# A change to a kernel

A Trainium2 kernel in raw Bass. Each change is traced through the code before it is run; then its result is given, and at the end why.

## The inputs

From the reference program:

~~~python
D_MODEL = 1024
BATCH = 1
SEQ = 512
DEPTH = 2
DEC_BATCH = 8
DEC_SEQ = 4
PAST_LEN = 4096
PAGE_SIZE = 128
D_FF = 2816
ML_HEADS = 4
ML_DK = 128
ML_DV = D_MODEL // ML_HEADS
GLA_HEADS = 4
GLA_DK = 128
GLA_DV = D_MODEL // GLA_HEADS
GLA_RANK = 16
GLA_TAU = 16.0
LRU_WIDTH = D_MODEL
LRU_BLOCKS = 8
LRU_BW = LRU_WIDTH // LRU_BLOCKS
LRU_C = 8.0
CONV_W = 4
CHUNK = 64
N_BRANCH = 3
EPS = 1e-6
ML_QK = ML_HEADS * ML_DK
GLA_QK = GLA_HEADS * GLA_DK
SPLITS = (ML_QK, ML_QK, D_MODEL, D_MODEL, 2 * ML_HEADS, GLA_QK, GLA_QK, D_MODEL, D_MODEL, GLA_RANK, LRU_WIDTH, LRU_WIDTH, N_BRANCH * D_MODEL)
D_IN = ML_QK * 2 + D_MODEL * 2 + 2 * ML_HEADS + GLA_QK * 2 + D_MODEL * 2 + GLA_RANK + LRU_WIDTH * 2 + N_BRANCH * D_MODEL
kernel_name = 'hybrid_mlstm_gla_rglru_macaron_step'
F32 = jnp.float32
~~~

The reference program's inputs, by name, type and shape:

~~~text
x_prompt: float32 [1, 512, 1024]
x_sample: float32 [8, 4, 1024]
state_mlstm_C: float32 [2, 8, 4, 256, 128]
state_mlstm_n: float32 [2, 8, 4, 128]
state_mlstm_m: float32 [2, 8, 4]
state_gla_S: float32 [2, 8, 4, 128, 256]
state_lru_h: float32 [2, 8, 1024]
state_lru_conv: float32 [2, 8, 3, 1024]
norm_ffn1: float32 [2, 1024]
w_ffn1_in: float32 [2, 1024, 5632]
w_ffn1_out: float32 [2, 2816, 1024]
norm_mix: float32 [2, 1024]
w_in: float32 [2, 1024, 11288]
b_ml_if: float32 [2, 8]
g_ml_norm: float32 [2, 1024]
w_gla_lr2: float32 [2, 16, 512]
b_gla_gate: float32 [2, 512]
g_gla_norm: float32 [2, 1024]
w_conv: float32 [2, 4, 1024]
b_conv: float32 [2, 1024]
w_lru_a: float32 [2, 8, 128, 128]
b_lru_a: float32 [2, 1024]
w_lru_i: float32 [2, 8, 128, 128]
b_lru_i: float32 [2, 1024]
lru_lambda: float32 [2, 1024]
w_out: float32 [2, 1024, 1024]
norm_ffn2: float32 [2, 1024]
w_ffn2_in: float32 [2, 1024, 5632]
w_ffn2_out: float32 [2, 2816, 1024]
norm_final: float32 [1024]
~~~

## The kernel

This version passes the check below. Parts that the changes do not touch are left out, as marked.

~~~python
from contextlib import ExitStack
import concourse.bass as bass
from concourse import mybir
F32 = mybir.dt.float32
F32R = mybir.dt.float32r
I32 = mybir.dt.int32
ALU = mybir.AluOpType
ACT = mybir.ActivationFunctionType
ds = bass.ds
P = 128
D = 1024
KT = D // P
DEPTH = 2
T = 512
SEQS, TS = 8, 4
NS = SEQS * TS
N = T + NS
HALF = N // 2
FF = 2816
HEADS = 4
DK = 128
DV = D // HEADS
C = 128
NC = T // C
EPS = 1e-6
NEG = -1e30
LEVELS = [64, 32, 16, 8, 4, 2, 1]
NL = len(LEVELS)
NLS = 2
# ... lines 30 to 43 left out
LAYER_BLOCKS = BLK_FFN2 + FFN_BLOCKS
# ... lines 45 to 47 left out
LAYER_TILES = TILE_FFN2 + FFN_TILES
V_MIX, V_FFN2, V_NEXT, V_GML, V_GGLA = 0, 8, 16, 24, 32
V_CONV, V_BCONV, V_BA, V_BI, V_LAM, V_BGLA = 40, 72, 80, 88, 96, 104
# ... lines 51 to 55 left out
def spread(ap, dim, n):
    shape = list(ap.shape)
    shape[dim] = n
    return ap.broadcast_to(shape)
class Chain:
    def __init__(self, eng, sem, ready):
        self.eng, self.sem, self.ready, self.n = eng, sem, ready, 0
        self.spare = eng.alloc_register(f"{sem.name}_spare")
        eng.reg_mov(self.spare, 1)
    def hold(self):
        self.eng.reg_alu(self.spare, self.spare, 1, ALU.max)
# ... lines 67 to 72 left out
    def link(self, ins):
        self.n += 1
        ins.then_inc(self.sem, 1)
        self.eng.wait_ge(self.sem, self.n)
CONST_LOADS = 10
def trunk(nc, x_T, w_up1, w_down1, w_mix, w_gates, w_o, w_up2, w_down2, vec, b_if, w_lr2, w_ra, w_ri, consts, level_masks,
          m0, c0, n0, s0, h0, conv0, o_y, o_pc, o_pm, o_ps, o_ph, o_pconv,
          o_sc, o_sn, o_sm, o_ss, o_sh, o_sconv, rows_dram):
    with ExitStack() as ctx:
        def sb(name, shape, dt=F32, where=ctx):
            return where.enter_context(nc.sbuf_tensor(name, shape, dt))
        def sem(name):
            return ctx.enter_context(nc.semaphore(name))
# ... lines 86 to 92 left out
        V = sb("vectors", [P, V_ALL])
        ones = sb("ones", [P, P])
        ident = sb("ident", [P, P])
        eps_t = sb("eps_t", [P, 1])
# ... lines 97 to 114 left out
        t8 = sb("t8", [P, SEQS])
# ... lines 116 to 125 left out
        heads = ExitStack()
# ... lines 127 to 129 left out
        heads = ExitStack()
        qT = sb("qT", [P, N], where=heads)
        kT = sb("kT", [P, N], where=heads)
        qs = sb("qs", [P, N], where=heads)
        val = sb("val", [P, NC + 1, DV + P], where=heads)
        seven = sb("seven", [P, NL, N], where=heads)
        wS = sb("wS", [P, N], where=heads)
        Kw = sb("Kw", [P, NC, P], where=heads)
        Kts = sb("Kts", [NS, P], where=heads)
        Kws = sb("Kws", [NS, SEQS, P], where=heads)
# ... lines 140 to 146 stand in the diff
        cols = sb("cols", [P, 8], where=heads)
        lr2 = sb("lr2", [P, P], where=heads)
        heads.close()
        lru = ExitStack()
        mh = sb("mh", [P, KT, N], F32R, lru)
# ... lines 152 to 158 stand in the diff
        tt = sb("tt", [P, N], where=lru)
        hseq = sb("hseq", [P, 2, N], where=lru)
# ... lines 161 to 173 left out
        Q = psum("mix", [P, 4, 512])
# ... lines 175 to 179 left out
        tile_free = sem("tile_free")
# ... lines 181 to 190 left out
        gate_in = sem("gate_in")
# ... lines 192 to 198 stand in the diff
        init_done = sem("init_done")
        a_rows = sem("a_rows_loaded")
# ... lines 201 to 215 stand in the diff
        l_act = sem("l_act")
# ... lines 217 to 220 left out
        RB, SI, EM, Ex = seven[:, 0:4, :], seven[:, 4, :], seven[:, 5, :], seven[:, 6, :]
        glr = xg[64:80, :]
        kh, bc, eb = sq, acc, sd
        def halves(ap):
            return ap.rearrange("p (a b) -> p a b", a=2)
        def banks(p):
            return p[:, :, 0:HALF]
# ... lines 228 to 313 left out
        def _(pe):
# ... lines 315 to 368 left out
            def value_tiles(t, j):
                for which, starts in enumerate(([c * C for c in range(NC)], [N - C])):
                    pe.wait_ge(tile_free, t + which + 1)
# ... lines 372 to 378 left out
                    mm.then_inc(tile_done, 1)
            def pair_block(n, t, j, after_first=None):
                block_ready(n)
                tile(t, 0, KT, 2 * P, 0, weights=(wh[:, j], wl[:, j]))
                if after_first:
                    after_first()
                tile(t + 1, 1, KT, 2 * P, P, weights=(wh[:, j], wl[:, j]))
            def gate_block(L):
# ... lines 387 to 391 left out
                for c in range(NC + 1):
                    tok = c * C if c < NC else N - C
                    mm = pe.matmul(Q[:, 2, c:c + 1], acc[:, tok:tok + C], ones[:, 0:1], start=True, stop=True)
                mm.then_inc(norm_sum, 1)
            def sample_states(b_, v, out_col, lhs_of):
                for s_ in range(SEQS):
                    mm = pe.matmul(Q[:, b_, out_col + s_ * TS:out_col + (s_ + 1) * TS], lhs_of(s_, v),
# ... lines 399 to 407 stand in the diff
                for h in range(2):
                    mm = pe.matmul(Q[:, b_ + h, 0:HALF], ones[:], src[:, h * HALF:(h + 1) * HALF], start=True, stop=True)
                mm.then_inc(done, 1)
            def mlstm_head(L, i):
# ... lines 412 to 414 left out
                pair_block(n, t, 0)
                block_ready(n + 1)
# ... lines 417 to 423 stand in the diff
                for c in range(NC):
                    sl = slice(c * C, (c + 1) * C)
                    pe.transpose(Q[:, 1, sl], kT[:, sl], ident[:])
                sm = slice(T, N)
                pe.matmul(Q[0:NS, 2, 0:NS], kT[:, sm], qT[:, sm], start=True, stop=True)
                pe.transpose(Q[0:NS, 2, NS:NS + P], kT[:, sm], ident[:])
                for c in range(NC + 1):
                    m = C if c < NC else NS
# ... lines 432 to 478 stand in the diff
                mm.then_inc(b_z, 1)
# ... lines 480 to 524 stand in the diff
                        for c in range(NC):
                            sl = slice(c * C, (c + 1) * C)
                            pe.matmul(Q[:, v, sl], val[:, c, vs], wS[:, sl], start=True, stop=c == 0)
                            if c:
                                pe.matmul(Q[:, v, sl], Cst[:, c - 1, vs], qs[:, sl], start=False, stop=True)
                    pe.wait_ge(b_cs, B * 16 + 16)
                    for v in range(2):
                        pe.matmul(Q[:, 2, v * NS:(v + 1) * NS], val[0:NS, NC, v * P:(v + 1) * P], wS[0:NS, sm],
# ... lines 533 to 556 stand in the diff
                pair_block(n, t, s0_)
                gates(0)
# ... lines 559 to 584 left out
        def _(act):
# ... lines 586 to 596 left out
            def ln_1p_exp_neg_abs(dst, src, done):
                chain.link(act.activation(dst, src, ACT.Abs))
                chain.link(act.activation(dst, dst, ACT.Exp, scale=-1.0))
                act.activation(dst, dst, ACT.Ln, bias=one_t[0:dst.shape[0], :]).then_inc(done, 1)
# ... lines 601 to 604 left out
            for m in range(KT):
                if m:
                    act.wait_ge(acc_ready, m)
                act.activation(sq[:], x[:, m, :], ACT.Square).then_inc(sq_ready, 1)
            def norm_root(k, tokens_too=False):
# ... lines 610 to 612 left out
                act.activation(halves(sd[:]), banks(Q[:, 0:2]), ACT.Sqrt, bias=eps_t[:],
                               scale=1.0 / D).then_inc(sd_ready, 1)
            def tile_taken(t):
                act.wait_ge(tile_free, t + 3)
            def squares(t, m):
                tile_taken(t)
                act.activation(sq[:], x[:, m, :], ACT.Square).then_inc(sq_ready, 1)
# ... lines 620 to 633 left out
            def gate_tiles(t):
# ... lines 635 to 652 stand in the diff
                act.wait_ge(a_rows, B * 16 + 16)
                act.activation(SI, RB[:, 1, :], ACT.Exp)
                act.activation(EM, RB[:, 2, :], ACT.Exp).then_inc(a_si, 1)
                act.wait_ge(state_stored, stored)
                act.dma_start(CS[:], c0[L, i]).then_inc(a_cs, 16)
                act.dma_start(nS[:, 0, :], n0[L, i]).then_inc(a_cs, 16)
                act.wait_ge(a_exin, B + 1)
                for c in range(NC):
                    sl = slice(c * C, (c + 1) * C)
                    act.activation(Ex[:, sl], Ex[:, sl], ACT.Exp, bias=cols[:, c:c + 1])
                act.activation(Ex[0:NS, T:N], Ex[0:NS, T:N], ACT.Exp, bias=cols[0:NS, NC:NC + 1]).then_inc(a_ex, 1)
                gates = gate_tiles(t + 4)
# ... lines 665 to 686 stand in the diff
                act.wait_ge(b_diff, B + 1)
                inv = 1.0 / 16.0
                act.activation(seven[:, 0:NL - NLS, 0:T], seven[:, 0:NL - NLS, 0:T], ACT.Exp, scale=inv)
                act.activation(seven[:, NL - NLS:NL, :], seven[:, NL - NLS:NL, :], ACT.Exp, scale=inv)
                act.activation(eb[:], bc[:], ACT.Exp, scale=inv)
# ... lines 692 to 706 stand in the diff
                def gates(j):
# ... lines 708 to 711 left out
                    act.activation(halves(ii[:]), banks(Q[:, 2:4]), ACT.Sigmoid,
                                   bias=V[:, ds(g + V_BI, 1)]).then_inc(l_sig, 1)
# ... lines 714 to 716 left out
                    act.activation(tt[:], rr[:], ACT.Tanh, scale=nc8[:, ds(c, 1)]).then_inc(l_at, 1)
                    act.wait_ge(l_min, k + 1)
                    act.activation(tt[:], tt[:], ACT.Sqrt).then_inc(l_mult, 1)
# ... lines 720 to 729 left out
            with act.Fori(0, DEPTH) as L:
# ... lines 731 to 737 left out
                act.dma_start(o_pm[L], m_out[:, 0:1]).then_inc(state_stored, 16)
# ... lines 739 to 747 stand in the diff
                with act.Fori(0, KT // 4) as i:
                    act.dma_start(wra[:], w_ra[L, i]).then_inc(l_w, 16)
                    act.dma_start(wri[:], w_ri[L, i]).then_inc(l_w, 16)
# ... lines 751 to 762 left out
        def _(dve):
# ... lines 764 to 767 left out
            def tile_ready(t):
                dve.wait_ge(tile_done, t + 3)
            def take(t, slot, dst, scale=None):
# ... lines 771 to 775 left out
                ins.then_inc(tile_free, 1)
                dve.wait_ge(tile_free, t + 3)
            def prepare(m, g_col, n_sq):
# ... lines 779 to 782 left out
                tt_(acc[:], acc[:], sq[:], ALU.add).then_inc(acc_ready, 1)
                dve.wait_ge(acc_ready, n_sq + 1)
            def residual(t, slot, m, scale):
                tile_ready(t)
                stt(halves(x[:, m, :]), banks(pair[slot]), scale, halves(x[:, m, :]),
                    ALU.mult, ALU.add).then_inc(tile_free, 1)
# ... lines 789 to 825 left out
            for l in range(DEPTH):
                s_ = slice(l * KT, (l + 1) * KT)
                lam = V[:, l * V_COLS + V_LAM:l * V_COLS + V_LAM + KT]
                link(ts_(t8[:, 0:KT], lam, -1.0, 0.0, ALU.mult, ALU.max))
                link(tt_(t8[:, 0:KT], t8[:, 0:KT], c8[:, s_], ALU.add))
                link(ts_(c8[:, s_], t8[:, 0:KT], -8.0, None, ALU.mult))
# ... lines 832 to 839 stand in the diff
            dve.wait_ge(lru_done, 1)
# ... lines 841 to 844 left out
            def gate_rows(L):
# ... lines 846 to 850 left out
                tt_(halves(glr), g[64:80], rs2[64:80], ALU.mult).then_inc(tile_free, GATE_TILES)
                link(ts_(R[4], R[4], bif[:, ds(L, 1), 0], None, ALU.add))
                ts_(R[5], R[5], bif[:, ds(L, 1), 1], None, ALU.add).then_inc(gate_in, 1)
# ... lines 854 to 870 left out
                sv = [r[:, T:N].rearrange("p (s t) -> p s t", t=TS) for r in R]
                link(tt_(sv[1], sv[0], spread(m0_.unsqueeze(2), 2, TS), ALU.add))
# ... lines 873 to 885 stand in the diff
                if kind == "silu":
                    link(tt_(Gm[:, v, :], Gm[:, v, :], tg[:], ALU.mult))
                if kind == "branch":
                    link(stt(Gm[:, v, :], Gm[:, v, :], V[:, ds(g_col, 1)], tg[:], ALU.mult, ALU.mult))
            def states(c_, width, dec, b_of, up, done, base):
                dve.wait_ge(up, base + (c_ + 1))
                src = Q[:, b_of(c_), 0:width]
                if c_ == 0:
                    ins = dve.tensor_copy(Cst[:, 0, 0:width], src)
                else:
# ... lines 896 to 922 stand in the diff
                chain.restart()
                take(t, 0, qT[:])
# ... lines 925 to 928 left out
                link(tt_(Ex[:, 0:T].rearrange("p (c t) -> p c t", c=NC),
# ... lines 930 to 937 stand in the diff
                dve.wait_ge(a_ex, B + 1)
# ... lines 939 to 941 left out
                link(tt_(Kw[:], Q[:, 1, :].rearrange("p (c t) -> p c t", c=NC),
                         spread(exv[:, :, C - 1:C], 2, P), ALU.mult))
# ... lines 944 to 982 stand in the diff
                chain.restart()
                dve.wait_ge(b_z, B + 1)
                z, l_, la = seven[:, 0, :], seven[:, 1, :], seven[:, 2, :]
                ts_(halves(z), banks(Q[:, 0:2]), V[:, ds(L * V_COLS + i + V_BGLA, 1)], None,
                    ALU.add).then_inc(b_zin, 1)
# ... lines 988 to 990 left out
                for l in range(NL):
# ... lines 992 to 997 left out
                    ins = tt_(ev[:, :, 0, :], mid, bv[:, :, 0, :], ALU.subtract)
# ... lines 999 to 1004 left out
                take(t, 0, qT[:], DK ** -0.5)
# ... lines 1006 to 1011 stand in the diff
                    for a, src in ((1, qT), (0, kT)):
                        sv = src[:, 0:m_].rearrange("p (n a h) -> p n a h", a=2, h=h_)
# ... lines 1014 to 1023 stand in the diff
                    ring(r)
                    av = wS[:, 0:T].rearrange("p (c t) -> p c t", c=NC)
                    src = Q[:, r % 4, :].rearrange("p (c t) -> p c t", c=NC)
                    if r == 0:
                        ins = tt_(av, src, spread(ident[:].unsqueeze(1), 1, NC), ALU.mult)
                    else:
                        chain.hold()
# ... lines 1031 to 1042 stand in the diff
                As = wS[0:NS, T:N]
                link(tt_(As, Q[0:NS, 1, 0:NS], ident[0:NS, 0:NS], ALU.mult))
                for e in range(NLS):
# ... lines 1046 to 1063 stand in the diff
                chain.restart()
                def at(j):
                    return i * 4 + (2 * j2 + j)
                def take_x(j):
# ... lines 1068 to 1071 left out
                    tt_(lxs[:, j, :, 3:3 + TS],
                        pair[j][:, 1, T - HALF:HALF].rearrange("p (s t) -> p s t", t=TS),
                        rstd[:, T:N].rearrange("p (s t) -> p s t", t=TS), ALU.mult).then_inc(tile_free, 1)
# ... lines 1075 to 1087 stand in the diff
                    ins.then_inc(l_xc, 1)
                    dve.tensor_copy(pcv[:, at(j), :], lxp[:, j, T:T + 3])
                    dve.tensor_copy(scv[:, at(j), :, :], lxs[:, j, :, TS:TS + 3])
                def recur(j):
                    k = pr * 2 + j
# ... lines 1093 to 1099 stand in the diff
                    starts = slice(T, N, TS)
                    link(tt_(t8[:], aa[:, starts], h0t[:, at(j), :], ALU.mult))
# ... lines 1102 to 1106 left out
                def take_y(v):
                    take(t + 2 + v, v, lyg[:, v, :])
# ... lines 1109 to 1116 stand in the diff
                for v in range(2):
# ... lines 1118 to 1125 left out
                dve.memset(t8[:], 0.0).then_inc(lru_done, 1)
                dve.wait_ge(lru_done, pr + 2)
            with dve.Fori(0, DEPTH) as L:
# ... lines 1129 to 1131 left out
                gate_rows(L)
# ... lines 1133 to 1143 stand in the diff
                    lru_pair(L, i, 0)
# ... lines 1145 to 1155 left out
            for m in range(KT):
                g = (DEPTH - 1) * V_COLS + V_NEXT + m
                stt(x[:, m, :], x[:, m, :], V[:, g:g + 1], rstd[:], ALU.mult, ALU.mult).then_inc(y_ready, 1)
# ... lines 1159 to 1163 left out
    xs = np.concatenate([a["x_prompt"][0], a["x_sample"].reshape(NS, D)])
# ... lines 1165 to 1171 left out
        first = 0
# ... lines 1173 to 1200 left out
    conv = a["w_conv"].reshape(DEPTH, 4 * D)
# ... lines 1202 to 1263 left out
~~~

## The check

Each version is built for the chip and then run in the instruction-level simulator with its race detector on. The run must end, and the outputs must be finite and agree with the reference within bounds. A version can fail by a data race, a semaphore race, a deadlock, NaN or inf, wrong values, a read of memory that it has not written, or a refusal by the build. The simulator fills memory that was never written with NaN and refuses most reads of bytes that still belong to an earlier tile. The race detector takes semaphore waits and drains, with what follows from them, as order. Queue order serves between TensorE's matmuls and transposes, except in the row-tile case below; on another engine it does not order a compute instruction's write after an earlier compute instruction's read, whatever the distance. It also counts as data races, when nothing orders them, two engines on one PSUM bank and 32-partition quadrant, reads included; two matmuls from different row tiles of one tiling mode into one bank and quadrant; and two Pool instructions in which different Q7 cores both read or both write the same 16 partitions, the cores being counted from each operand's start partition. A wait on an engine's compute instruction covers its earlier compute instructions. Most reads of SBUF or PSUM bytes last written under another tensor's name are refused, padding included.

## Change 1, to the kernel above

~~~diff
--- before.py
+++ after.py
@@ -140,7 +140,8 @@
         Cst = sb("Cst", [P, NC, DV + P], where=heads)
         CS = sb("CS", [P, SEQS, DV], where=heads)
         nS = sb("nS", [P, 2, SEQS], where=heads)
-        nB = sb("nB", [P, SEQS, P], where=heads)
+        qn = sb("qn", [P, NS], where=heads)
+        hsq = sb("hsq", [P, 2, N], where=heads)
         Hh = sb("Hh", [P, 2, N], where=heads)
         Gm = sb("Gm", [P, 2, N], where=heads)
         tg = sb("tg", [P, N], where=heads)
@@ -152,7 +153,7 @@
         ml = sb("ml", [P, KT, N], F32R, lru)
         lxp = sb("lxp", [P, 2, T + 3], where=lru)
         lxs = sb("lxs", [P, 2, SEQS, TS + 3], where=lru)
-        xc = sb("xc", [P, N], where=lru)
+        xc = sb("xc", [P, 2, N], where=lru)
         rr = sb("rr", [P, N], where=lru)
         ii = sb("ii", [P, N], where=lru)
         aa = sb("aa", [P, N], where=lru)
@@ -192,7 +193,9 @@
         gate_ln = sem("gate_ln")
         rows_ready = sem("rows_ready")
         rows_stored = sem("rows_stored")
-        head_done = sem("head_done")
+        root_done = sem("root_done")
+        head_samples = sem("head_samples")
+        heads_done = sem("heads_done")
         state_stored = sem("state_stored")
         gate_act = sem("gate_act")
         dve_chain, act_chain, pool_chain = sem("dve_chain"), sem("act_chain"), sem("pool_chain")
@@ -201,15 +204,14 @@
         a_cs = sem("a_state_loaded")
         a_si, a_exin, a_ex = sem("a_si"), sem("a_exp_in"), sem("a_exp")
         a_scores, a_kw, a_u, a_c = sem("a_scores"), sem("a_weights"), sem("a_update"), sem("a_state")
-        a_out, a_h, a_us, a_csd = sem("a_out"), sem("a_h"), sem("a_sample_update"), sem("a_sample_state")
+        a_den, a_out, a_h, a_us = sem("a_denominator"), sem("a_out"), sem("a_h"), sem("a_sample_update")
         a_mean, a_hc, a_sq, a_sqs = sem("a_mean"), sem("a_centred"), sem("a_squares"), sem("a_square_sum")
-        a_var, a_sd = sem("a_var"), sem("a_sd")
+        a_var = sem("a_var")
         b_lr, b_cs = sem("b_lr_loaded"), sem("b_state_loaded")
         b_z, b_zin, b_ln, b_diff, b_exp = sem("b_z"), sem("b_z_in"), sem("b_ln"), sem("b_diff"), sem("b_exp")
         b_fac, b_ring, b_took = sem("b_factors"), sem("b_ring_full"), sem("b_ring_took")
         b_u, b_c, b_out, b_h = sem("b_update"), sem("b_state"), sem("b_out"), sem("b_h")
-        b_us, b_csd, b_sq, b_sqs = sem("b_sample_update"), sem("b_sample_state"), sem("b_squares"), sem("b_square_sum")
-        b_var, b_sd = sem("b_var"), sem("b_sd")
+        b_us, b_sq, b_sqs, b_var = sem("b_sample_update"), sem("b_squares"), sem("b_square_sum"), sem("b_var")
         l_vec, l_w = sem("l_vectors_loaded"), sem("l_weights_loaded")
         l_xc, l_ri, l_sig, l_at, l_min, l_mult = (sem("l_conv"), sem("l_gates"), sem("l_sigmoids"), sem("l_decay"),
                                                   sem("l_mult_in"), sem("l_mult"))
@@ -399,9 +401,9 @@
                                    qs[:, T + s_ * TS:T + (s_ + 1) * TS], start=False, stop=s_ == SEQS - 1,
                                    skip_group_check=True)
                 return mm
-            def sample_updates(done):
-                for s_ in range(SEQS):
-                    mm = pe.matmul(Q[:, s_ // 2, s_ % 2 * DV:(s_ % 2 + 1) * DV], Kws[:, s_, :],
+            def sample_updates(half, done):
+                for e in range(SEQS // 2):
+                    mm = pe.matmul(Q[:, 2 + e // 2, e % 2 * DV:(e % 2 + 1) * DV], Kws[:, half * SEQS // 2 + e, :],
                                    val[0:NS, NC, 0:DV], start=True, stop=True)
                 mm.then_inc(done, 1)
             def column_sum(src, b_, done):
@@ -417,7 +419,8 @@
                 value_tiles(t + 2, 1)
                 pe.wait_ge(tile_free, t + 6)
                 pe.wait_ge(a_rows, B * 16 + 16)
-                pe.wait_ge(head_done, L * (2 * HEADS) + i + 1)
+                pe.wait_ge(root_done, L * (2 * HEADS) + i + 1)
+                pe.wait_ge(head_samples, L * (4 * HEADS) + i * 2 + 1)
                 for c in range(NC):
                     sl = slice(c * C, (c + 1) * C)
                     pe.matmul(Q[:, 0, sl], kT[:, sl], qT[:, sl], start=True, stop=True)
@@ -432,47 +435,45 @@
                     mm = pe.matmul(Q[0:m, 2, 200 + c:201 + c], RB[0:1, 3, c * C:c * C + m], ones[0:1, 0:1],
                                    start=True, stop=True)
                 mm.then_inc(a_scores, 1)
-                def update(c):
-                    sl = slice(0, DV + P)
-                    pe.matmul(Q[:, 3 - c % 2, sl], Kw[:, c, :], val[:, c, sl], start=True, stop=True).then_inc(a_u, 1)
-                def updates_01():
+                def updates():
                     pe.wait_ge(a_kw, B + 1)
-                    update(0)
-                    update(1)
-                pair_block(n + 2, t + 4, 0, updates_01)
-                for c in (2, 3):
-                    pe.wait_ge(a_c, B * NC + (c - 1))
-                    update(c)
-                def outputs():
-                    pe.wait_ge(a_c, B * NC + NC)
-                    for v in range(3):
-                        vs = slice(v * P, (v + 1) * P)
-                        for c in range(NC):
-                            sl = slice(c * C, (c + 1) * C)
-                            pe.matmul(Q[:, v, sl], val[:, c, vs], wS[:, sl], start=True, stop=c == 0)
-                            if c:
-                                pe.matmul(Q[:, v, sl], Cst[:, c - 1, vs], qs[:, sl], start=False, stop=True)
-                    pe.wait_ge(a_cs, B * 32 + 32)
-                    for v in range(3):
-                        pe.matmul(Q[:, 3, v * NS:(v + 1) * NS], val[0:NS, NC, v * P:(v + 1) * P], wS[0:NS, sm],
-                                  start=True, stop=False, skip_group_check=True)
-                        sample_states(3, v, v * NS, lambda s_, v_: CS[:, s_, v_ * P:(v_ + 1) * P] if v_ < 2
-                                      else nB[:, s_, :])
-                    pe.matmul(Q[:, 3, 3 * NS:3 * NS + SEQS], Kts[:], Ex[0:NS, T + TS - 1:N:TS],
-                              start=True, stop=True).then_inc(a_out, 1)
-                pair_block(n + 3, t + 6, 1, outputs)
-                pe.wait_ge(a_h, B + 1)
-                sample_updates(a_us)
-                pe.wait_ge(a_csd, B + 1)
-                column_sum(wS, 0, a_mean)
+                    for c in range(NC):
+                        pe.matmul(Q[:, c, 0:DV + P], Kw[:, c, :], val[:, c, :], start=True, stop=True).then_inc(a_u, 1)
+                pair_block(n + 2, t + 4, 0, updates)
+                def numerators(v):
+                    vs = slice(v * P, (v + 1) * P)
+                    for c in range(NC):
+                        sl = slice(c * C, (c + 1) * C)
+                        pe.matmul(Q[:, v, sl], val[:, c, vs], wS[:, sl], start=True, stop=c == 0)
+                        if c:
+                            pe.matmul(Q[:, v, sl], Cst[:, c - 1, vs], qs[:, sl], start=False, stop=True)
+                    pe.matmul(Q[:, 3, v * NS:(v + 1) * NS], val[0:NS, NC, vs], wS[0:NS, sm],
+                              start=True, stop=False, skip_group_check=True)
+                pe.wait_ge(a_c, B * NC + NC)
+                numerators(2)
+                pe.matmul(Q[:, 3, 2 * NS:3 * NS], ones[:], qn[:], start=False, stop=True,
+                          skip_group_check=True).then_inc(a_den, 1)
+                pe.wait_ge(a_cs, B * 32 + 32)
+                for v in range(2):
+                    numerators(v)
+                    sample_states(3, v, v * NS, lambda s_, v_: CS[:, s_, v_ * P:(v_ + 1) * P])
+                pe.matmul(Q[:, 3, 3 * NS:3 * NS + SEQS], Kts[:], Ex[0:NS, T + TS - 1:N:TS],
+                          start=True, stop=True).then_inc(a_out, 1)
+                def mean():
+                    pe.wait_ge(a_h, B + 1)
+                    column_sum(wS, 0, a_mean)
+                    sample_updates(0, a_us)
+                pair_block(n + 3, t + 6, 1, mean)
                 pe.wait_ge(a_sqs, B + 1)
-                column_sum(qs, 2, a_var)
+                column_sum(hsq[:, 0], 0, a_var)
+                pe.wait_ge(head_samples, L * (4 * HEADS) + i * 2 + 2)
+                sample_updates(1, a_us)
             def gla_head(L, i):
                 B = L * HEADS + i
                 n = L * LAYER_BLOCKS + i * HEAD_BLOCKS + (BLK_MIX + HEADS * HEAD_BLOCKS)
                 t = L * LAYER_TILES + i * HEAD_TILES + (TILE_MIX + GATE_TILES + HEADS * HEAD_TILES)
                 pe.wait_ge(b_lr, B * 16 + 16)
-                pe.wait_ge(head_done, L * (2 * HEADS) + HEADS + 1 + i)
+                pe.wait_ge(root_done, L * (2 * HEADS) + HEADS + 1 + i)
                 for h in range(2):
                     mm = pe.matmul(Q[:, h, 0:HALF], lr2[64:80, :], xg[64:80, h * HALF:(h + 1) * HALF],
                                    start=True, stop=True)
@@ -480,45 +481,37 @@
                 pair_block(n, t, 0)
                 block_ready(n + 1)
                 value_tiles(t + 2, 1)
-                pe.wait_ge(b_fac, B + 1)
+                sm = slice(T, N)
                 def ring(r):
                     if r >= 4:
                         pe.wait_ge(b_took, B * 10 + (r - 3))
                     return r % 4
-                def scores(r):
-                    q = ring(r)
+                def scores():
+                    pe.wait_ge(b_fac, B + 1)
+                    for r in range(NL + 1):
+                        q = ring(r)
+                        for c in range(NC):
+                            sl = slice(c * C, (c + 1) * C)
+                            lhs, rhs = (kT[:, sl], qT[:, sl]) if r == 0 else (seven[:, r - 1, sl], seven[:, r - 1, sl])
+                            mm = pe.matmul(Q[:, q, sl], lhs, rhs, start=True, stop=True)
+                        mm.then_inc(b_ring, 1)
+                    q = ring(NL + 1)
                     for c in range(NC):
                         sl = slice(c * C, (c + 1) * C)
-                        lhs, rhs = (kT[:, sl], qT[:, sl]) if r == 0 else (seven[:, r - 1, sl], seven[:, r - 1, sl])
-                        mm = pe.matmul(Q[:, q, sl], lhs, rhs, start=True, stop=True)
+                        mm = pe.transpose(Q[:, q, sl], kh[:, sl], ident[:])
                     mm.then_inc(b_ring, 1)
-                for r in range(4):
-                    scores(r)
-                def more_scores():
-                    for r in range(4, 8):
-                        scores(r)
-                pair_block(n + 2, t + 4, 0, more_scores)
-                q = ring(8)
+                    q = ring(NL + 2)
+                    pe.transpose(Q[0:NS, q, P:2 * P], kh[:, sm], ident[:])
+                    pe.matmul(Q[0:NS, q, 0:NS], kT[:, sm], qT[:, sm], start=True, stop=True)
+                    for e in range(NLS):
+                        lv = seven[:, NL - NLS + e, sm]
+                        mm = pe.matmul(Q[0:NS, q, (e + 1) * NS:(e + 2) * NS], lv, lv, start=True, stop=True)
+                    mm.then_inc(b_ring, 1)
+                pair_block(n + 2, t + 4, 0, scores)
+                pe.wait_ge(b_took, B * 10 + 10)
                 for c in range(NC):
-                    sl = slice(c * C, (c + 1) * C)
-                    mm = pe.transpose(Q[:, q, sl], kh[:, sl], ident[:])
-                mm.then_inc(b_ring, 1)
-                q = ring(9)
-                sm = slice(T, N)
-                pe.transpose(Q[0:NS, q, P:2 * P], kh[:, sm], ident[:])
-                pe.matmul(Q[0:NS, q, 0:NS], kT[:, sm], qT[:, sm], start=True, stop=True)
-                for e in range(NLS):
-                    lv = seven[:, NL - NLS + e, sm]
-                    mm = pe.matmul(Q[0:NS, q, (e + 1) * NS:(e + 2) * NS], lv, lv, start=True, stop=True)
-                mm.then_inc(b_ring, 1)
-                def update(c):
-                    pe.matmul(Q[:, 2 + c % 2, 0:DV], Kw[:, c, :], val[:, c, 0:DV], start=True, stop=True).then_inc(b_u, 1)
-                def updates_outputs():
-                    pe.wait_ge(b_took, B * 10 + 10)
-                    for c in range(NC):
-                        if c >= 2:
-                            pe.wait_ge(b_c, B * NC + (c - 1))
-                        update(c)
+                    pe.matmul(Q[:, c, 0:DV], Kw[:, c, :], val[:, c, 0:DV], start=True, stop=True).then_inc(b_u, 1)
+                def outputs():
                     pe.wait_ge(b_c, B * NC + NC)
                     for v in range(2):
                         vs = slice(v * P, (v + 1) * P)
@@ -533,24 +526,24 @@
                                   start=True, stop=False, skip_group_check=True)
                         mm = sample_states(2, v, v * NS, lambda s_, v_: CS[:, s_, v_ * P:(v_ + 1) * P])
                     mm.then_inc(b_out, 1)
-                pair_block(n + 3, t + 6, 1, updates_outputs)
-                pe.wait_ge(b_h, B + 1)
-                sample_updates(b_us)
-                pe.wait_ge(b_csd, B + 1)
+                pair_block(n + 3, t + 6, 1, outputs)
                 pe.wait_ge(b_sqs, B + 1)
-                column_sum(qs, 0, b_var)
+                column_sum(hsq[:, 0], 0, b_var)
+                sample_updates(0, b_us)
+                pe.wait_ge(head_samples, L * (4 * HEADS) + i * 2 + (2 * HEADS + 2))
+                sample_updates(1, b_us)
             def lru_pair(L, i, j2):
                 pr = L * (KT // 2) + i * 2 + j2
                 n = L * LAYER_BLOCKS + i * 6 + (BLK_MIX + 2 * HEADS * HEAD_BLOCKS + 3 * j2)
                 t = L * LAYER_TILES + i * 12 + (TILE_MIX + GATE_TILES + 2 * HEADS * HEAD_TILES + 6 * j2)
-                if j2 == 0:
-                    pe.wait_ge(l_w, L * 64 + i * 32 + 32)
                 def gates(j):
+                    if j2 == 0 and j == 0:
+                        pe.wait_ge(l_w, L * 64 + i * 32 + 32)
                     pe.wait_ge(l_xc, pr * 2 + (j + 1))
                     pe.wait_ge(l_sig, pr * 2 + (j + 1))
                     for w_, b_ in ((wra, 0), (wri, 2)):
                         for h in range(2):
-                            mm = pe.matmul(Q[:, b_ + h, 0:HALF], w_[:, 2 * j2 + j, :], xc[:, h * HALF:(h + 1) * HALF],
+                            mm = pe.matmul(Q[:, b_ + h, 0:HALF], w_[:, 2 * j2 + j, :], xc[:, j, h * HALF:(h + 1) * HALF],
                                            start=True, stop=True)
                     mm.then_inc(l_ri, 1)
                 s0_ = j2 % 2
@@ -635,18 +628,17 @@
                 for v in range(2):
                     tile_taken(t + v)
                     act.activation(Gm[:, v, :], tg[:], ACT.Sigmoid).then_inc(gate_act, 1)
-                yield
                 for v in range(2):
+                    yield
                     tile_taken(t + 2 + v)
                     act.activation(tg[:], tg[:], ACT.Sigmoid).then_inc(gate_act, 1)
-            def head_root(bank, done):
-                act.activation(halves(seven[:, 2, :]), banks(Q[:, bank:bank + 2]), ACT.Sqrt, bias=eps_t[:],
-                               scale=1.0 / DV).then_inc(done, 1)
+            def head_root():
+                act.activation(halves(hsq[:, 1, :]), banks(Q[:, 0:2]), ACT.Sqrt, bias=eps_t[:],
+                               scale=1.0 / DV).then_inc(root_done, 1)
             def mlstm_head(L, i):
                 B = L * HEADS + i
                 t = L * LAYER_TILES + i * HEAD_TILES + (TILE_MIX + GATE_TILES)
                 stored = L * (16 * STORES) + i * 48 + 32
-                act.wait_ge(head_done, L * (2 * HEADS) + i + 1)
                 act.wait_ge(rows_stored, L * 16 + 16)
                 act.dma_start(RB.rearrange("p a b -> p (a b)"),
                               spread(rows_dram[ds(i, 1), :], 0, P)).then_inc(a_rows, 16)
@@ -665,22 +657,23 @@
                 next(gates)
                 act.wait_ge(a_c, B * NC + NC)
                 act.dma_start(o_pc[L, i], Cst[:, NC - 1, 0:DV + 1]).then_inc(state_stored, 16)
+                next(gates)
+                act.wait_ge(a_hc, B + 1)
+                act.activation(hsq[:], Hh[:], ACT.Square).then_inc(a_sq, 1)
                 next(gates, None)
-                act.wait_ge(a_csd, B + 1)
+                act.wait_ge(a_var, B + 1)
+                head_root()
+                act.wait_ge(head_samples, L * (4 * HEADS) + i * 2 + 3)
                 act.dma_start(o_sc[L, i], CS[:]).then_inc(state_stored, 16)
                 act.dma_start(o_sn[L, i], nS[:, 1, :]).then_inc(state_stored, 16)
-                act.wait_ge(a_hc, B + 1)
-                act.activation(seven[:, 0:2, :], Hh[:], ACT.Square).then_inc(a_sq, 1)
-                act.wait_ge(a_var, B + 1)
-                head_root(2, a_sd)
-            def gla_head(L, i):
+            def gla_head(L, i, last=False):
                 B = L * HEADS + i
                 t = L * LAYER_TILES + i * HEAD_TILES + (TILE_MIX + GATE_TILES + HEADS * HEAD_TILES)
                 stored = L * (16 * STORES) + i * 32 + (32 + 48 * HEADS)
-                act.wait_ge(head_done, L * (2 * HEADS) + i + (HEADS + 1))
-                act.dma_start(lr2[64:80, :], w_lr2[L, i]).then_inc(b_lr, 16)
                 chain.restart()
                 act.wait_ge(b_zin, B + 1)
+                if not last:
+                    act.dma_start(lr2[64:80, :], w_lr2[L, i + 1]).then_inc(b_lr, 16)
                 ln_1p_exp_neg_abs(seven[:, 1, :], seven[:, 0, :], b_ln)
                 act.wait_ge(state_stored, stored)
                 act.dma_start(CS[:], s0[L, i]).then_inc(b_cs, 16)
@@ -692,15 +685,16 @@
                 act.activation(kh[:], kh[:], ACT.Exp, scale=inv).then_inc(b_exp, 1)
                 gates = gate_tiles(t + 4)
                 next(gates)
-                next(gates, None)
                 act.wait_ge(b_c, B * NC + NC)
                 act.dma_start(o_ps[L, i], Cst[:, NC - 1, 0:DV]).then_inc(state_stored, 16)
+                next(gates)
                 act.wait_ge(b_h, B + 1)
-                act.activation(seven[:, 0:2, :], Hh[:], ACT.Square).then_inc(b_sq, 1)
-                act.wait_ge(b_csd, B + 1)
+                act.activation(hsq[:], Hh[:], ACT.Square).then_inc(b_sq, 1)
+                next(gates, None)
+                act.wait_ge(b_var, B + 1)
+                head_root()
+                act.wait_ge(head_samples, L * (4 * HEADS) + i * 2 + (2 * HEADS + 3))
                 act.dma_start(o_ss[L, i], CS[:]).then_inc(state_stored, 16)
-                act.wait_ge(b_var, B + 1)
-                head_root(0, b_sd)
             def lru_pair(L, i, j2):
                 pr = L * (KT // 2) + i * 2 + j2
                 t = L * LAYER_TILES + i * 12 + (TILE_MIX + GATE_TILES + 2 * HEADS * HEAD_TILES + 6 * j2)
@@ -739,9 +733,11 @@
                 act.dma_start(o_sm[L], m_out[:, 1:]).then_inc(state_stored, 16)
                 with act.Fori(0, HEADS) as i:
                     mlstm_head(L, i)
-                with act.Fori(0, HEADS) as i:
+                act.dma_start(lr2[64:80, :], w_lr2[L, 0]).then_inc(b_lr, 16)
+                with act.Fori(0, HEADS - 1) as i:
                     gla_head(L, i)
-                act.wait_ge(head_done, L * (2 * HEADS) + (2 * HEADS + 1))
+                gla_head(L, HEADS - 1, last=True)
+                act.wait_ge(heads_done, L + 1)
                 act.wait_ge(state_stored, L * (16 * STORES) + 16 * (STORES - 4))
                 act.dma_start(h0t[:], h0[L]).then_inc(l_vec, 16)
                 act.dma_start(cv0[:], conv0[L]).then_inc(l_vec, 16)
@@ -832,8 +828,10 @@
                 link(ts_(nc8[:, s_], t8[:, 0:KT], 8.0, None, ALU.mult))
             dve.memset(t8[:], 0.0).then_inc(tile_free, 2)
             dve.wait_ge(tile_free, 2)
-            dve.memset(t8[:], 0.0).then_inc(head_done, 1)
-            dve.wait_ge(head_done, 1)
+            dve.memset(t8[:], 0.0).then_inc(root_done, 1)
+            dve.wait_ge(root_done, 1)
+            dve.memset(t8[:], 0.0).then_inc(head_samples, 1)
+            dve.wait_ge(head_samples, 1)
             dve.memset(t8[:], 0.0).then_inc(l_sig, 1)
             dve.wait_ge(l_sig, 1)
             dve.memset(t8[:], 0.0).then_inc(lru_done, 1)
@@ -873,13 +871,18 @@
                 link(dve.tensor_copy(m_out[:, 0:1], R[7][:, T - 1:T]))
                 dve.tensor_copy(m_out[:, 1:], R[7][:, T + TS - 1:N:TS]).then_inc(rows_ready, 1)
             def take_values(t):
+                take_prompt_values(t)
+                take_sample_values(t + 1)
+            def take_prompt_values(t):
                 tile_ready(t)
                 tt_(val[:, 0:NC, 0:DV], pair[0][:].rearrange("p a (b v) -> p (a b) v", b=2),
                     spread(rstdT[:, 0:NC].unsqueeze(2), 2, DV), ALU.mult).then_inc(tile_free, 1)
-                tile_ready(t + 1)
+                dve.wait_ge(tile_free, t + 3)
+            def take_sample_values(t):
+                tile_ready(t)
                 ts_(val[0:NS, NC, 0:DV], pair[1][C - NS:C, 0, 0:DV], rstdT[C - NS:C, NC:NC + 1], None,
                     ALU.mult).then_inc(tile_free, 1)
-                dve.wait_ge(tile_free, t + 4)
+                dve.wait_ge(tile_free, t + 3)
             def take_gate(L, i, t, slot, v, acts, kind, g_col):
                 take(t, slot, tg[:])
                 dve.wait_ge(gate_act, acts + 1)
@@ -896,27 +899,36 @@
                     ins = stt(Cst[:, c_, 0:width], Cst[:, c_ - 1, 0:width], dec(c_), src, ALU.mult, ALU.add)
                 ins.then_inc(done, 1)
                 dve.wait_ge(done, base + (c_ + 1))
-            def sample_states(decay):
-                for s_ in range(SEQS):
+            def sample_states(decay, half, updated, k_up, number):
+                dve.wait_ge(updated, k_up + 1)
+                for e in range(SEQS // 2):
+                    s_ = half * SEQS // 2 + e
                     k = T + s_ * TS + TS - 1
                     ins = stt(CS[:, s_, :], CS[:, s_, :], decay[:, k:k + 1],
-                              Q[:, s_ // 2, s_ % 2 * DV:(s_ % 2 + 1) * DV], ALU.mult, ALU.add)
-                return ins
-            def finish_head(L, i, sd_sem, sd_at, first, number):
-                dve.wait_ge(sd_sem, sd_at)
-                link(dve.reciprocal(seven[:, 3, :], seven[:, 2, :]))
-                r = spread(seven[:, 3, :].unsqueeze(1), 1, 2)
-                link(tt_(Hh[:], Hh[:], Gm[:], ALU.mult))
+                              Q[:, 2 + e // 2, e % 2 * DV:(e % 2 + 1) * DV], ALU.mult, ALU.add)
+                ins.then_inc(head_samples, 1)
+                dve.wait_ge(head_samples, number + 2)
+            def square_sum(squared, k, done):
+                dve.wait_ge(squared, k + 1)
+                tt_(hsq[:, 0, :], hsq[:, 0, :], hsq[:, 1, :], ALU.add).then_inc(done, 1)
+                dve.wait_ge(done, k + 1)
+            def merge_head(i, first, number, done=None):
+                dve.wait_ge(root_done, number + 2)
+                link(dve.reciprocal(hsq[:, 1, :], hsq[:, 1, :]))
+                r = spread(hsq[:, 1, :].unsqueeze(1), 1, 2)
                 mo_ = merged[:, ds(i * 2, 2), :]
                 if first:
-                    ins = tt_(mo_, Hh[:], r, ALU.mult)
+                    link(tt_(mo_, Hh[:], r, ALU.mult))
                 else:
                     link(tt_(Hh[:], Hh[:], r, ALU.mult))
                     ins = tt_(mo_, mo_, Hh[:], ALU.add)
-                ins.then_inc(head_done, 1)
-                dve.wait_ge(head_done, number + 2)
-            def mlstm_head(L, i):
+                    if done is None:
+                        link(ins)
+                    else:
+                        ins.then_inc(done, 1)
+            def mlstm_head(L, i, first=False):
                 B = L * HEADS + i
+                number = L * (2 * HEADS) + i
                 t = L * LAYER_TILES + i * HEAD_TILES + (TILE_MIX + GATE_TILES)
                 acts = L * (8 * HEADS) + i * 4
                 gcol = L * V_COLS + i * 2 + V_GML
@@ -930,8 +942,6 @@
                          RB[:, 0, 0:T].rearrange("p (c t) -> p c t", c=NC),
                          spread(neg_p[:].unsqueeze(1), 1, NC), ALU.add))
                 link(tt_(Ex[0:NS, T:N], RB[0:NS, 0, T:N], neg_s[:], ALU.add))
-                dve.wait_ge(a_cs, B * 32 + 32)
-                link(dve.tensor_copy(nB[:], spread(nS[:, 0, :].unsqueeze(2), 2, P)))
                 dve.wait_ge(a_scores, B + 1)
                 link(dve.tensor_copy(cols[0:NS, NC:NC + 1], Q[0:NS, 2, 200 + NC:201 + NC]))
                 dve.tensor_copy(cols[:, 0:NC], Q[:, 2, 200:200 + NC]).then_inc(a_exin, 1)
@@ -944,39 +954,40 @@
                 link(dve.tensor_copy(Kts[:], Q[0:NS, 2, NS:NS + P]))
                 tt_(Kws[:], spread(Kts[:].unsqueeze(1), 1, SEQS),
                     spread(Ex[0:NS, T + TS - 1:N:TS].unsqueeze(2), 2, P), ALU.mult).then_inc(a_kw, 1)
-                def state(c_):
-                    states(c_, DV + P, lambda c: SI[:, c * C + C - 1:(c + 1) * C], lambda c: 3 - c % 2,
-                           a_u, a_c, B * NC)
+                if not first:
+                    merge_head(i - 1, True, number - 1)
+                dve.wait_ge(a_cs, B * 32 + 32)
+                link(tt_(qn[:].rearrange("p (s t) -> p s t", t=TS), qs[:, T:N].rearrange("p (s t) -> p s t", t=TS),
+                         spread(nS[:, 0, :].unsqueeze(2), 2, TS), ALU.mult))
                 take_gate(L, i, t + 4, 0, 0, acts, "sigmoid", None)
-                state(0)
-                state(1)
+                for c in range(NC):
+                    states(c, DV + P, lambda c: SI[:, c * C + C - 1:(c + 1) * C], lambda c: c, a_u, a_c, B * NC)
                 take_gate(L, i, t + 5, 1, 1, acts + 1, "sigmoid", None)
-                state(2)
-                state(3)
-                take_gate(L, i, t + 6, 0, 0, acts + 2, "branch", gcol)
-                dve.wait_ge(a_out, B + 1)
+                dve.wait_ge(a_den, B + 1)
                 for sl, den in ((slice(0, T), Q[:, 2, :]), (slice(T, N), Q[:, 3, 2 * NS:3 * NS])):
                     link(stt(tg[:, sl], den, -1.0, EM[:, sl], ALU.mult, ALU.max))
                     link(tt_(tg[:, sl], tg[:, sl], den, ALU.max))
                 link(dve.reciprocal(tg[:], tg[:]))
+                link(tt_(nS[:, 1, :], nS[:, 0, :], SI[:, T + TS - 1:N:TS], ALU.mult))
+                dve.wait_ge(a_out, B + 1)
                 link(tt_(Hh[:, :, 0:T], Q[:, 0:2, :], spread(tg[:, 0:T].unsqueeze(1), 1, 2), ALU.mult))
                 link(tt_(Hh[:, :, T:N], Q[:, 3, 0:2 * NS].rearrange("p (v t) -> p v t", v=2),
                          spread(tg[:, T:N].unsqueeze(1), 1, 2), ALU.mult))
-                link(tt_(nS[:, 1, :], nS[:, 0, :], SI[:, T + TS - 1:N:TS], ALU.mult))
                 link(tt_(nS[:, 1, :], nS[:, 1, :], Q[:, 3, 3 * NS:3 * NS + SEQS], ALU.add))
                 tt_(wS[:], Hh[:, 0, :], Hh[:, 1, :], ALU.add).then_inc(a_h, 1)
-                take_gate(L, i, t + 7, 1, 1, acts + 3, "branch", gcol + 1)
-                dve.wait_ge(a_us, B + 1)
-                sample_states(SI).then_inc(a_csd, 1)
+                take_gate(L, i, t + 6, 0, 0, acts + 2, "branch", gcol)
                 dve.wait_ge(a_mean, B + 1)
                 for v in range(2):
                     ins = stt(halves(Hh[:, v, :]), banks(Q[:, 0:2]), -1.0 / DV, halves(Hh[:, v, :]), ALU.mult, ALU.add)
                 ins.then_inc(a_hc, 1)
-                dve.wait_ge(a_sq, B + 1)
-                tt_(qs[:], seven[:, 0, :], seven[:, 1, :], ALU.add).then_inc(a_sqs, 1)
-                finish_head(L, i, a_sd, B + 1, True, L * (2 * HEADS) + i)
-            def gla_head(L, i):
+                sample_states(SI, 0, a_us, B * 2, number * 2)
+                square_sum(a_sq, B, a_sqs)
+                take_gate(L, i, t + 7, 1, 1, acts + 3, "branch", gcol + 1)
+                link(tt_(Hh[:], Hh[:], Gm[:], ALU.mult))
+                sample_states(SI, 1, a_us, B * 2 + 1, number * 2 + 1)
+            def gla_head(L, i, first=False):
                 B = L * HEADS + i
+                number = L * (2 * HEADS) + i + HEADS
                 t = L * LAYER_TILES + i * HEAD_TILES + (TILE_MIX + GATE_TILES + HEADS * HEAD_TILES)
                 acts = L * (8 * HEADS) + i * 4 + 4 * HEADS
                 gcol = L * V_COLS + i * 2 + V_GGLA
@@ -1006,6 +1017,8 @@
                 take(t + 1, 1, kT[:])
                 dve.wait_ge(b_exp, B + 1)
                 for l in range(NL):
+                    if l == NL // 2:
+                        take_prompt_values(t + 2)
                     h_ = LEVELS[l]
                     m_ = N if l >= NL - NLS else T
                     ev = seven[:, l, 0:m_].rearrange("p (n a h) -> p n a h", a=2, h=h_)
@@ -1014,10 +1027,9 @@
                         tt_(ev[:, :, a, :], ev[:, :, a, :], sv[:, :, a, :], ALU.mult)
                 tt_(qs[:], qT[:], eb[:], ALU.mult)
                 link(tt_(kh[:], kh[:], kT[:], ALU.mult))
-                take_values(t + 2)
+                take_sample_values(t + 3)
                 dve.memset(t8[:], 0.0).then_inc(b_fac, 1)
-                def took():
-                    return B * 10
+                take_gate(L, i, t + 4, 0, 0, acts, "silu", None)
                 def ring(r):
                     dve.wait_ge(b_ring, B * 10 + (r + 1))
                 def level(r):
@@ -1031,12 +1043,8 @@
                         ins = dve.copy_predicated(av, spread(masks[:, r - 1, :].unsqueeze(1), 1, NC), src)
                     ins.then_inc(b_took, 1)
                     dve.wait_ge(b_took, B * 10 + (r + 1))
-                for r in range(4):
+                for r in range(NL + 1):
                     level(r)
-                take_gate(L, i, t + 4, 0, 0, acts, "silu", None)
-                for r in range(4, 8):
-                    level(r)
-                take_gate(L, i, t + 5, 1, 1, acts + 1, "silu", None)
                 ring(8)
                 dve.tensor_copy(Kw[:], Q[:, 0, :].rearrange("p (c t) -> p c t", c=NC)).then_inc(b_took, 1)
                 ring(9)
@@ -1046,18 +1054,19 @@
                     link(dve.copy_predicated(As, masks[0:NS, NL - NLS + e, 0:NS], Q[0:NS, 1, (e + 1) * NS:(e + 2) * NS]))
                 tt_(Kws[:], spread(Q[0:NS, 1, P:2 * P].unsqueeze(1), 1, SEQS),
                     spread(seqm[:].unsqueeze(2), 2, P), ALU.mult).then_inc(b_took, 1)
+                take_gate(L, i, t + 5, 1, 1, acts + 1, "silu", None)
+                for c in range(NC):
+                    states(c, DV, lambda c_: eb[:, c_ * C + C - 1:(c_ + 1) * C], lambda c_: c_, b_u, b_c, B * NC)
+                merge_head(HEADS - 1 if first else i - 1, first, number - 1)
                 take_gate(L, i, t + 6, 0, 0, acts + 2, "branch", gcol)
-                for c in range(NC):
-                    states(c, DV, lambda c_: eb[:, c_ * C + C - 1:(c_ + 1) * C], lambda c_: 2 + c_ % 2, b_u, b_c, B * NC)
                 dve.wait_ge(b_out, B + 1)
                 dve.tensor_copy(Hh[:, :, 0:T], Q[:, 0:2, :])
                 dve.tensor_copy(Hh[:, :, T:N], Q[:, 2, 0:2 * NS].rearrange("p (v t) -> p v t", v=2)).then_inc(b_h, 1)
+                square_sum(b_sq, B, b_sqs)
                 take_gate(L, i, t + 7, 1, 1, acts + 3, "branch", gcol + 1)
-                dve.wait_ge(b_us, B + 1)
-                sample_states(eb).then_inc(b_csd, 1)
-                dve.wait_ge(b_sq, B + 1)
-                tt_(qs[:], seven[:, 0, :], seven[:, 1, :], ALU.add).then_inc(b_sqs, 1)
-                finish_head(L, i, b_sd, B + 1, False, L * (2 * HEADS) + HEADS + i)
+                link(tt_(Hh[:], Hh[:], Gm[:], ALU.mult))
+                sample_states(eb, 0, b_us, B * 2, number * 2)
+                sample_states(eb, 1, b_us, B * 2 + 1, number * 2 + 1)
             def lru_pair(L, i, j2):
                 pr = L * (KT // 2) + i * 2 + j2
                 t = L * LAYER_TILES + i * 12 + (TILE_MIX + GATE_TILES + 2 * HEADS * HEAD_TILES + 6 * j2)
@@ -1075,13 +1084,13 @@
                     dve.wait_ge(tile_free, t + (j + 3))
                 def conv(j):
                     col = L * V_COLS + i * 4 + (2 * j2 + j)
-                    xs = xc[:, T:N].rearrange("p (s t) -> p s t", t=TS)
+                    xs = xc[:, j, T:N].rearrange("p (s t) -> p s t", t=TS)
                     w = [V[:, ds(col + (V_CONV + KT * a), 1)] for a in range(4)]
                     b = V[:, ds(col + V_BCONV, 1)]
-                    ts_(xc[:, 0:T], lxp[:, j, 0:T], w[0], b, ALU.mult, ALU.add)
+                    ts_(xc[:, j, 0:T], lxp[:, j, 0:T], w[0], b, ALU.mult, ALU.add)
                     link(ts_(xs, lxs[:, j, :, 0:TS], w[0], b, ALU.mult, ALU.add))
                     for a in range(1, 4):
-                        stt(xc[:, 0:T], lxp[:, j, a:a + T], w[a], xc[:, 0:T], ALU.mult, ALU.add)
+                        stt(xc[:, j, 0:T], lxp[:, j, a:a + T], w[a], xc[:, j, 0:T], ALU.mult, ALU.add)
                         ins = stt(xs, lxs[:, j, :, a:a + TS], w[a], xs, ALU.mult, ALU.add)
                         if a < 3:
                             link(ins)
@@ -1093,7 +1102,7 @@
                     dve.wait_ge(l_at, k + 1)
                     link(tt_(hseq[:, j, :], aa[:], aa[:], ALU.mult))
                     stt(tt[:], hseq[:, j, :], 1.0, tt[:], ALU.add, ALU.mult).then_inc(l_min, 1)
-                    link(tt_(ii[:], ii[:], xc[:], ALU.mult))
+                    link(tt_(ii[:], ii[:], xc[:, j, :], ALU.mult))
                     dve.wait_ge(l_mult, k + 1)
                     link(dve.memset(tt[:, 0:1], 1.0))
                     link(tt_(ii[:], ii[:], tt[:], ALU.mult))
@@ -1109,8 +1118,8 @@
                 take_x(0)
                 conv(0)
                 take_x(1)
+                conv(1)
                 recur(0)
-                conv(1)
                 take_y(0)
                 recur(1)
                 take_y(1)
@@ -1133,11 +1142,15 @@
                 dve.wait_ge(rows_ready, L + 1)
                 chain.restart()
                 link(dve.memset(val[:, :, DV:DV + P], 1.0))
-                with dve.Fori(0, HEADS) as i:
+                mlstm_head(L, 0, first=True)
+                with dve.Fori(1, HEADS) as i:
                     mlstm_head(L, i)
-                with dve.Fori(0, HEADS) as i:
+                gla_head(L, 0, first=True)
+                with dve.Fori(1, HEADS) as i:
                     gla_head(L, i)
                 chain.restart()
+                merge_head(HEADS - 1, False, L * (2 * HEADS) + (2 * HEADS - 1), heads_done)
+                dve.wait_ge(heads_done, L + 1)
                 dve.wait_ge(l_vec, L * 32 + 32)
                 link(dve.memset(lxp[:, :, 0:3], 0.0))
                 with dve.Fori(0, KT // 4) as i:
~~~

### Trace

1. The hunks in order.
 - `nB` (4096 B a partition) goes; `qn` [P, 32] (128 B) and `hsq` [P, 2, 544] (4352 B) come, in `heads`.
 - `xc` gets a second half, +2176 B, in `lru`.
 - `head_done` splits into `root_done`, `head_samples` (two per head) and `heads_done`; `a_den` is new; `a_csd`, `a_sd`, `b_csd`, `b_sd` go.
 - PE `sample_updates` works in halves on banks 2 and 3.
 - mLSTM on PE: four updates into banks 0 to 3, denominator first with `a_den`, then numerators, mean, first sample half, variance, second half.
 - GLA on PE: all scores between tiles t+4 and t+5, updates in four banks, variance before the samples.
 - LRU: the `l_w` wait moves into `gates(0)`, `xc[:, j]`.
 - ACT: gate generator yields twice, squares into `hsq`, root into `hsq[:, 1]`, `lr2` loaded one head ahead, last GLA head peeled.
 - DVE: value takes split, samples halved, merge of the previous head deferred, first heads peeled, `conv(1)` before `recur(0)`.

2. Space: `heads` grows by 4480 - 4096 = 384 B and `lru` by 2176 B. The other sizes are left out in part, so no total can be formed.

3. `root_done` counts. DVE seeds it with 1 and waits for it. Head number h on PE waits for h+1: `L * (2 * HEADS) + i + 1` in mLSTM, and `L * (2 * HEADS) + HEADS + 1 + i` in GLA. That is 1 for the first head of all, 5 for GLA head 0 and 9 for layer 1's first head, so every earlier root has been read out of banks 0 and 1. `merge_head(..., number - 1)` waits for `number + 1`, the previous head's root. The final merge waits for 8L + 9, all eight roots of the layer. These agree.

4. `head_samples` counts. The seed is 1 and each head adds 2. mLSTM PE waits for 16L + 2i + 1 at its start, +2 before the second half; ACT stores at +3. GLA uses 16L + 2i + 10 and + 11, which is 2·number + 2 and + 3 with number = 8L + 4 + i. DVE's own waits are `number + 2` with 2·number and 2·number + 1 passed. The values match.

5. Does a GLA head's start, which waits on `root_done` but not on `head_samples`, overwrite banks 2 and 3 while DVE still reads samples? Its first matmuls go to banks 0 and 1. Banks 2 and 3 are first written in `scores()` after `pe.wait_ge(b_fac, B + 1)`. DVE increments `b_fac` after passing the previous head's `dve.wait_ge(head_samples, number + 2)`, so those reads are ordered first.

6. `lr2` prefetch. The load for i+1 follows `act.wait_ge(b_zin, B + 1)`; `b_zin` follows `b_z`, the matmul that read `lr2`. The load for i was already complete by `pe.wait_ge(b_lr, B * 16 + 16)`, so two loads never share `b_lr` in flight. Four loads per layer give 16 each, as the wait expects.

7. `hsq`. ACT writes both halves with Square after `a_hc` or `b_h`. DVE's deferred merge reads `hsq[:, 1]` earlier in its program than either increment. `square_sum` waits for `a_sq`; `column_sum(hsq[:, 0], 0, a_var)` follows `a_sqs`; the root overwrites `hsq[:, 1]` after `a_var`. First write precedes first read under that name.

8. Gate generator. In mLSTM ACT does t+4 and t+5, then t+6 before the `a_hc` wait, then t+7 before `a_var`. DVE takes t+6 before `a_hc` and t+7 after `square_sum`. PE runs t+6, `mean`, t+7, then waits for `a_sqs`. No cycle appears: each wait's producer stands earlier on its engine than anything blocked on it.

9. mLSTM updates. PE writes `Q[:, c, 0:DV + P]` for c = 0 to 3 after `a_kw`, by which DVE has read the scores in banks 0, 1 and 2. DVE's `states` reads bank c after the matching `a_u`. PE then waits for `a_c >= B * NC + NC`, so all four banks are free. `qn` was written before those `a_c` increments on DVE, with `link`, so the ones-matmul reads finished data.

10. Accumulation in bank 3. `numerators(2)` ends with a start=True matmul into `Q[:, 3, 64:96]`, and the `qn` matmul adds there. Later start=True matmuls into columns 0:32 and 32:64 clear only bits of bank 3, not data, as the Trainium skill's PSUM page says; the denominator group is closed, so its sum survives. The v=0 group is also closed before v=1 starts. Values are right.

11. What orders DVE's denominator read against PE's next writes to bank 3? The matmul with `qn` carries `.then_inc(a_den, 1)`. PE then runs `pe.wait_ge(a_cs, B * 32 + 32)`, which only DMAs increment, and goes on:
 `for v in range(2): numerators(v)` followed by `sample_states(3, v, v * NS, ...)`.
 With v = 0 this writes bank 0, then `Q[:, 3, 0:32]`, then eight sample matmuls into the same columns. With v = 1 it writes bank 1, then `Q[:, 3, 32:64]`. Last comes `Q[:, 3, 96:104]`, which increments `a_out`.
 DVE meanwhile runs `dve.wait_ge(a_den, B + 1)` and reads `Q[:, 2, :]`, then `den = Q[:, 3, 2 * NS:3 * NS]`, that is bank 3, columns 64:96, all 128 partitions, in two instructions. Its wait on `a_out` comes only after the reciprocal and the `nS` product.

12. Can an earlier wait close this? PE waits for no DVE increment between `a_den` and `a_out`; in the printed lines its next one is `a_h` inside `mean`. `numerators` and PE's `sample_states` are printed whole and contain no wait. The `a_cs` transfers are already complete, since DVE passed `dve.wait_ge(a_cs, B * 32 + 32)` before forming `qn`, so that wait delays nothing. Different columns do not help: the Trainium skill's PSUM page puts a collision at bank × 32-partition quadrant, whatever the address. M is 128 columns of `val`, so PE writes all four quadrants and DVE reads all four. The old order had one `a_out` after the last bank 3 write, which protected this read. The pair is unordered in the first mLSTM head of layer 0.

13. The rest of mLSTM: `column_sum(wS, 0, a_mean)` and `sample_updates(0, a_us)` follow `a_h`, after DVE's reads of banks 0, 1 and 3. The variance sum follows `a_sqs`, after DVE's mean read. The second sample half follows `head_samples`. These are ordered.

14. GLA and LRU. Updates into banks 0 to 3 follow `b_took >= 10B + 10`; outputs follow four `b_c`; the first sample half follows `b_sqs`, after the `b_out` reads. `gates(j)` reads `xc[:, j]` after its `l_xc`, and `conv(1)` writes the other half from the one `recur(0)` reads. The LRU's first gate matmuls follow `l_xc`, which follows `heads_done`, so the last root and samples have been read.

15. Ranking: one fault found. PE writes PSUM bank 3 for numerators 0 and 1 while DVE reads the denominator in that same bank, with no semaphore between. It is present on every head and is met in the first. No earlier refusal or hang shows in the printed lines. The forecast is a data race of the PSUM bank kind.

Verdict before the run: it fails with a data race (chance of passing: 4 in 100).

### Result

The version failed with a data race.

~~~text
PsumBankConflict: PSUM bank conflict (core 0): DVE READ(mix) and the earlier PE WRITE(mix) both use PSUM bank 7, partitions 0-31, and nothing orders them: the earlier instruction is PE instruction #3581 and engine DVE is only synchronized with PE instructions through #3565.
Prior Instruction I-2782 :  PE Matmult out=[dt.float32@mix_set+1564:[[2048, 128], [1, 4]]] in=[dt.float32@qs_set+540:[[544, 128], [1, 4]], dt.float32@CS_set+1792:[[2048, 128], [1, 128]]] start_tensor_calc=False stop_tensor_calc=True tile_size=(128, 128) tile_position=(0, 0) 
Current Instruction I-6943 : DVE TensorScalarPtr wait:S[dve_chain]>=11 out=[dt.float32@tg_set+512:[[544, 128], [1, 32]]] in=[dt.float32@mix_set+1600:[[2048, 128], [1, 32]], -1, dt.float32@seven_set+3232:[[3808, 128], [1, 32]]] op0=AluOpType.mult reverse0=False op1=AluOpType.max reverse1=False apply_transpose=False is_tensor_scalar_addr=False is_scalar_tensor_tensor=True is_tensor_tensor_scan=False negate_second_output=False  update:S[dve_chain]++1
Prior Instruction Traceback:
  File
~~~

## Trying a fix

Steps 11 and 12 found this fault. The DVE read at `mix_set+1600` is column 64 of Q's bank 3, the message's PSUM bank 7. The PE write at +1564, column 28, is #3581, the last v = 0 sample matmul; DVE is ordered only through #3565. DVE needs `a_out` before that read.

~~~diff
--- before.py
+++ after.py
@@ -966,9 +966,10 @@
                 dve.wait_ge(a_den, B + 1)
                 for sl, den in ((slice(0, T), Q[:, 2, :]), (slice(T, N), Q[:, 3, 2 * NS:3 * NS])):
+                    if sl.start == T:
+                        link(tt_(nS[:, 1, :], nS[:, 0, :], SI[:, T + TS - 1:N:TS], ALU.mult))
+                        dve.wait_ge(a_out, B + 1)
                     link(stt(tg[:, sl], den, -1.0, EM[:, sl], ALU.mult, ALU.max))
                     link(tt_(tg[:, sl], tg[:, sl], den, ALU.max))
-                link(dve.reciprocal(tg[:], tg[:]))
-                link(tt_(nS[:, 1, :], nS[:, 0, :], SI[:, T + TS - 1:N:TS], ALU.mult))
-                dve.wait_ge(a_out, B + 1)
+                    link(dve.reciprocal(tg[:, sl], tg[:, sl]))
                 link(tt_(Hh[:, :, 0:T], Q[:, 0:2, :], spread(tg[:, 0:T].unsqueeze(1), 1, 2), ALU.mult))
                 link(tt_(Hh[:, :, T:N], Q[:, 3, 0:2 * NS].rearrange("p (v t) -> p v t", v=2),
~~~

`a_out` rides on the last bank 3 matmul, so both sample denominator reads now follow every PE write there, and PE's next bank 3 write waits for `a_h`. The prompt denominator and its reciprocal stay behind `a_den`, in bank 2, which PE leaves alone until `a_h`. PE needs nothing from DVE between `a_den` and `a_out`, so no cycle forms. One more linked reciprocal is counted by the chain itself. The remaining risk is a later fault in the large change that this race hid. Chance of passing: 83 in 100.

The patched version passed the check.

The run confirms the missing order and shows no second fault; the patched version was not run on a chip. The patch cures the fault: the 32 sample columns wait for `a_out`, the last bank 3 write before `a_h`. It gives up the overlap of their denominator and reciprocal with the numerators, and keeps it for the 512 prompt columns. The moved `nS` product and the split reciprocal were not tested alone. That PE leaves banks 2 and 3 alone between `a_out` and `a_h` rests partly on left-out lines, since the body of `tile`, which `pair_block` calls before `mean`, is not printed.

## Why change 1 failed

The rule that decides the case is in the Trainium skill's PSUM page: exclusion between engines goes by bank and 32-partition quadrant, so disjoint columns do not help. In the kernel before the change the same read stood behind `dve.wait_ge(a_out, B + 1)`, with `a_out` on the last bank 3 write. A chip would be harmed where the accesses overlap in time: that page reports PSUM_COLLISION and wrong reads.

The trace in hindsight. Steps 11 and 12 decided it: they name the pair, the bank and the missing wait, and the message confirms all three.

One false phrase is in step 15, "It is present on every head". `a_den` exists only in `mlstm_head`, so it is in four of a layer's eight heads; GLA reads its bank 2 samples after `b_out`, which is on the last output write there, and the sample updates that reuse bank 2 wait for `b_sqs`.

Step 9's "DVE has read the scores in banks 0, 1 and 2" rests partly on left-out DVE lines between the `a_ex` wait and the `Kw` product. Step 12's "its next one is `a_h`" is not shown either: `pair_block` calls `block_ready` and `tile`, whose bodies are left out, before `mean`; both come after `a_out`, so the finding stands. Step 2's open space total gave no refusal here, as the failing version was built and ran. The patched version leaves the counts of steps 3 and 4 and the order of step 8 as they were, and its pass points to no fault there.

To carry over. When an earlier semaphore lets a reader start on part of a PSUM bank, list every write the producer still issues to that bank before a wait that orders it after the reader's accesses, and order each of them before or after those accesses; other columns of the same bank and quadrant still collide.
